# A change to a kernel

A Trainium2 kernel in Tile. Each change is traced through the code before it is run; then its result is given, and at the end why.

## The inputs

From the reference program:

~~~python
D_MODEL = 1024
BATCH = 1
SEQ = 2048
DEPTH = 1
GRID_W = 64
CTX_LEN = 256
D_INNER = 2 * D_MODEL
BRANCH_W = D_INNER // 4
RG_W = BRANCH_W
RG_HEADS = 8
RG_HD = RG_W // RG_HEADS
RG_CONV = 4
RG_C = 8.0
SC_W = BRANCH_W
SC_CONV = 3
FN_W = BRANCH_W
FN_GROUPS = 4
FN_GD = FN_W // FN_GROUPS
SSD_W = BRANCH_W
SSD_HD = 64
SSD_HEADS = SSD_W // SSD_HD
SSD_GROUPS = 2
SSD_STATE = 64
SSD_CONV = 4
SSD_CHUNK = 128
SSD_XBC = SSD_W + 2 * SSD_GROUPS * SSD_STATE
SSD_DT = 2 * SSD_HEADS
CONV4_PAD = (2, 1)
NORM_EPS = 1e-6
COL_WIDTHS = (RG_W, SSD_XBC, SSD_DT, RG_W, SSD_W, SC_W, SC_W, SC_W, SC_W, FN_W, FN_W)
SCAN_COLS = RG_W + SSD_XBC + SSD_DT
IN_COLS = sum(COL_WIDTHS)
kernel_name = "hybrid_rglru_conv_fourier_ssd_block"
_first_inputs = setup_inputs
_narrow_inputs = setup_inputs
~~~

The reference program's inputs, by name, type and shape:

~~~text
x: float32 [1, 2048, 1024]
c: float32 [1, 1024]
ctx: float32 [1, 256, 1024]
c_ctx: float32 [1024]
ada_w: float32 [1, 1024, 3072]
ada_b: float32 [1, 3072]
norm_w: float32 [1, 1024]
w_in: float32 [1, 1024, 5392]
w_out: float32 [1, 2048, 1024]
rg_conv_w: float32 [1, 4, 512]
rg_conv_b: float32 [1, 512]
rg_gate_a_w: float32 [1, 2, 8, 64, 64]
rg_gate_a_b: float32 [1, 2, 512]
rg_gate_x_w: float32 [1, 2, 8, 64, 64]
rg_gate_x_b: float32 [1, 2, 512]
rg_lambda: float32 [1, 2, 512]
sc_conv_w: float32 [1, 3, 512]
ssd_conv_w: float32 [1, 4, 768]
ssd_conv_b: float32 [1, 768]
ssd_dt_bias: float32 [1, 2, 8]
ssd_a_log: float32 [1, 2, 8]
ssd_d: float32 [1, 8]
ssd_norm_w: float32 [1, 512]
final_norm_w: float32 [1024]
~~~

## The kernel

This version passes the check below. Parts that the changes do not touch are left out, as marked.

~~~python
from contextlib import ExitStack
import numpy as np
import concourse.bass as bass
import concourse.tile as tile
from concourse import mybir
F32 = mybir.dt.float32
F32R = mybir.dt.float32r
BF16 = mybir.dt.bfloat16
AF = mybir.ActivationFunctionType
ALU = mybir.AluOpType
MUL, ADD, SUB, MIN, MAX = ALU.mult, ALU.add, ALU.subtract, ALU.min, ALU.max
T = 2048
TC = 256
D = 1024
EPS = 1e-6
NF = 258
C_NW, C_ADA, C_RGW, C_RGB = 0, 8, 24, 40
C_GA, C_GX, C_LAM, C_SCW = 44, 52, 60, 68
C_SSW, C_SSB, NCOL = 80, 104, 114
C_SNW = 110
B_RGX, B_XBC, B_RGG, B_SCB, B_SCC, B_SCX, B_SCG, B_FNG = 0, 4, 10, 14, 18, 22, 26, 30
NAMES = ["x", "ctx", "cc", "ada", "adag", "adabg", "cols", "wblk", "wz", "wfT", "wout",
         "gw", "dtb", "alog", "ssdd", "fnw",
         "ident", "maskf", "maskb", "ftab", "ctab", "alt"]
def constants():
    k = {}
    k["ident"] = np.eye(128, dtype=np.float32)
    r = np.arange(128)
    k["maskf"] = (r[None, :] >= r[:, None]).astype(np.float32)
# ... lines 30 to 38 left out
    for par in range(2):
        for w in range(4):
# ... lines 41 to 44 left out
            si[ph % 1024 == 0] = 0.0
            tabs.append(np.stack([co, si]).astype(np.float32))
    k["ctab"] = np.ascontiguousarray(np.stack(tabs).reshape(8, 2, 128, 2, NF).transpose(3, 0, 1, 2, 4))
    k["alt"] = np.where(f % 2 == 0, 1.0, -1.0).astype(np.float32)[None]
    return k
def fn_order():
    p0 = [g * 128 + k for g in range(4) for k in range(64)]
    q0 = [g * 128 + (64 if k == 0 else 128 - k) for g in range(4) for k in range(64)]
    return np.array(p0 + q0)
def layout(x, c, ctx, c_ctx, ada_w, ada_b, norm_w, w_in, w_out, rg_conv_w, rg_conv_b, rg_gate_a_w, rg_gate_a_b,
           rg_gate_x_w, rg_gate_x_b, rg_lambda, sc_conv_w, ssd_conv_w, ssd_conv_b, ssd_dt_bias, ssd_a_log, ssd_d,
           ssd_norm_w, final_norm_w):
    a = {}
    ca = np.ascontiguousarray
    a["x"] = ca(x[0])
    a["ctx"] = ca(ctx[0])
    a["cc"] = ca(np.stack([c[0].reshape(8, 128).T, c_ctx.reshape(8, 128).T], -1))
    a["ada"] = ca(ada_w[0][:, :2048].reshape(4, 2, 128, 2048).transpose(0, 2, 1, 3))
    a["adag"] = ca(ada_w[0][:, 2048:].reshape(8, 128, 1024))
    a["adabg"] = ca(ada_b[0][None, 2048:])
    def col(v):
        return v.reshape(-1, 128).T
    parts = [col(norm_w[0]), col(ada_b[0][:2048])]
    parts += [col(rg_conv_w[0][k]) for k in range(4)] + [col(rg_conv_b[0])]
# ... lines 69 to 71 left out
    parts += [col(ssd_conv_w[0][k]) for k in range(4)] + [col(ssd_conv_b[0]), col(ssd_norm_w[0])]
    a["cols"] = ca(np.concatenate(parts, 1))
    w = w_in[0]
    rgx, xbc, dtc = w[:, 0:512], w[:, 512:1280], w[:, 1280:1296]
    rgg, z = w[:, 1296:1808], w[:, 1808:2320]
    scb, scc, scx, scg = (w[:, 2320 + 512 * i:2832 + 512 * i] for i in range(4))
    fnx, fng = w[:, 4368:4880], w[:, 4880:5392]
    perm = fn_order()
    blocks = np.concatenate([rgx, xbc, rgg, scb, scc, scx, scg, fng[:, perm]], 1)
    nb = blocks.shape[1] // 128
    a["wblk"] = ca(blocks.reshape(8, 128, nb, 128).transpose(2, 1, 0, 3))
    wz = np.concatenate([z[:, :256], dtc, z[:, 256:]], 1)
    a["wz"] = ca(wz.reshape(8, 128, 528))
    a["wfT"] = ca(fnx.reshape(1024, 4, 128).transpose(1, 2, 0))
    wo = w_out[0]
    wo = np.concatenate([wo[:1024], wo[1024:1536][perm], wo[1536:]], 0)
    a["wout"] = ca(wo.reshape(16, 128, 1024))
    gw = np.zeros((128, 2, 2, 4, 128), np.float32)
    for d in range(2):
        for j, g in enumerate((rg_gate_a_w, rg_gate_x_w)):
            for hd in range(8):
                b, o = hd // 2, 64 * (hd % 2)
                gw[o:o + 64, d, j, b, o:o + 64] = g[0, d, hd]
    a["gw"] = gw
    a["dtb"] = ca(ssd_dt_bias[0].reshape(1, 16))
    a["alog"] = ca(ssd_a_log[0].reshape(1, 16))
    a["ssdd"] = ca(ssd_d[0].reshape(1, 8))
# ... lines 99 to 101 left out
def build(tc, A, out):
# ... lines 103 to 105 left out
    def pool_of(name, side=None, bufs=1):
        return tc.tile_pool(name=name, bufs=bufs, side=side, reuse_waits="tile")
    def f32(ap):
        return ap.bitcast(F32)
    def ld(dst, src):
        return nc.sync.dma_start(out=dst, in_=src)
    st = ld
    def copy_hi(dst, src):
        act.activation(dst, src, AF.Copy)
    def mm3(ps, wh, wl, xh, xl, start, stop):
        pe.matmul(ps, wh, xh, start=start, stop=False)
        pe.matmul(ps, wh, xl, start=False, stop=False)
        pe.matmul(ps, wl, xh, start=False, stop=stop)
    def softplus(pl, x, n, dst, scale_in=1.0, tag=None, bufs=None):
        t = [pl.tile([128, n], F32, name=f"sp{i}", tag=tag or f"sp{i}", bufs=bufs) for i in range(4)]
        y, e, s, p = t
        dve.tensor_scalar(y, x, scale_in, None, MUL)
        dve.scalar_tensor_tensor(e, y, -1.0, y, MUL, MAX)
        act.activation(e, e, AF.Exp, scale=-1.0)
        dve.tensor_scalar(s, e, 2.0, None, ADD)
        dve.reciprocal(s, s)
# ... lines 127 to 132 left out
        dve.tensor_scalar(y, y, 0.0, None, MAX)
        dve.scalar_tensor_tensor(dst, p, 2.0, y, MUL, ADD)
    es = ExitStack()
    cst = es.enter_context(pool_of("cst", left))
    hp = es.enter_context(pool_of("hp", left))
    ps = es.enter_context(tc.tile_pool(name="ps", bufs=1, space=bass.MemoryType.PSUM))
    dr = es.enter_context(tc.tile_pool(name="dr", bufs=1, space=bass.MemoryType.DRAM))
    def bank(tag):
        return ps.tile([128, 512], F32, name="ps_" + tag, tag=tag, bufs=2)
    nbank = [0]
    def mbank(four):
        nbank[0] += 1
        return bank("tr" if four and nbank[0] % 2 else "mm")
    def H16(name, dt=F32R, shape=(8, 512)):
        return hp.tile([128, *shape], dt, name=name, tag="H16", bufs=8)
    def one(name):
        return cst.tile([128, 1], F32, name=name, tag=name, bufs=4)
    ident = cst.tile([128, 128], F32, name="ident")
    cols = cst.tile([128, NCOL], F32, name="cols")
    cc = cst.tile([128, 8, 2], F32, name="cc")
    sil = cst.tile([128, 8, 2], F32, name="sil")
    ld(cc, A["cc"])
    ld(cols, A["cols"])
    ld(ident, A["ident"])
    th0 = cst.tile([128, 8, 2], F32, name="th0")
    act.activation(th0, cc, AF.Tanh, scale=0.5)
    dve.scalar_tensor_tensor(sil, th0, 1.0, cc, ADD, MUL)
    dve.tensor_scalar(sil, sil, 0.5, None, MUL)
    mhalf = cst.tile([128, 1], F32, name="mhalf")
    dve.memset(mhalf, -0.5)
    ssw = cst.tile([128, 30], F32, name="ssw")
    dve.tensor_scalar(ssw, cols[:, C_SSW:C_SSW + 30], 0.5, None, MUL)
    scw = cst.tile([128, 12], F32, name="scw")
    dve.tensor_scalar(scw, cols[:, C_SCW:C_SCW + 12], 0.5, None, MUL)
    gsc = cst.tile([128, 16], F32, name="gsc")
    dve.tensor_scalar(gsc, cols[:, C_GA:C_GA + 16], 0.5, None, MUL)
    wpe = ExitStack()
    wp = wpe.enter_context(pool_of("wp", left))
    def split(hi, lo, raw, eng):
        copy_hi(hi, raw)
        eng.tensor_tensor(lo, raw, f32(hi), SUB)
    wcount = [0]
    def wload(b):
        i = wcount[0] % 2
        wcount[0] += 1
        hi = wp.tile([128, 8, 128], F32R, name="whi", tag=f"whi{i}")
        lo = wp.tile([128, 8, 128], F32R, name="wlo", tag=f"wlo{i}")
        for j in range(2):
            raw = wp.tile([128, 4, 128], F32, name="wraw", tag="wraw", bufs=1)
            ld(raw, A["wblk"][b][:, 4 * j:4 * j + 4])
            split(hi[:, 4 * j:4 * j + 4], lo[:, 4 * j:4 * j + 4], raw, (pool, dve)[j])
        return hi, lo
    def proj(w, hh, hl, n=512, four=True):
        p = mbank(four)
        for k in range(8):
            mm3(p[:, :n], w[0][:, k], w[1][:, k], hh[:, k, :], hl[:, k, :], k == 0, k == 7)
        return p
    p1 = ExitStack()
    qw = p1.enter_context(pool_of("qw", right))
    q1 = p1.enter_context(pool_of("q1", right))
    qe = p1.enter_context(pool_of("qe", right))
    def xload(src):
        xt = q1.tile([128, 1024], F32, name="xt", tag="xt", bufs=4)
        ld(xt, src)
        return xt
    def norm_rows(xt):
        junk = q1.tile([128, 1024], BF16, name="junk")
        ss, rs = one("ss"), one("rs")
        act.activation(junk, xt, AF.Square, accum_out=ss)
        dve.tensor_scalar(rs, ss, 1.0 / D, EPS, MUL, ADD)
        pool.tensor_tensor(rs, rs, mhalf, ALU.pow)
        dve.tensor_scalar(xt, xt, rs, None, MUL)
        return xt
    sil4 = cst.tile([128, 8, 4], F32R, name="sil4")
    copy_hi(sil4[:, :, 0:2], sil)
    dve.tensor_tensor(sil4[:, :, 2:4], sil, f32(sil4[:, :, 0:2]), SUB)
    aps = [bank("ba"), bank("bb"), bank("ba"), bank("bb")]
    ars = [H16(f"adar{q}", F32, (2, 2048)) for q in range(4)]
    for q in range(4):
        for j in range(2):
            ld(ars[q][:, j], A["ada"][q, :, j])
    for q in range(4):
        ar = ars[q]
        ah, al = H16(f"adah{q}", F32R, (2, 2048)), H16(f"adal{q}", F32R, (2, 2048))
        for j in range(2):
            split(ah[:, j], al[:, j], ar[:, j], dve)
        for j in range(2):
            k = 2 * q + j
            for n in range(4):
                c = slice(512 * n, 512 * (n + 1))
                pe.matmul(aps[n][0:4, :], sil4[:, k], ah[:, j, c], start=(k == 0), stop=False)
                pe.matmul(aps[n][0:2, :], sil4[:, k, 0:2], al[:, j, c], start=False, stop=(k == 7))
    xcs = [norm_rows(xload(A["ctx"][128 * j:128 * (j + 1), :])) for j in range(2)]
    arow = hp.tile([4, 2048], F32, name="arow", tag="H16", bufs=8)
    for n in range(4):
        if n % 2:
            act.activation(arow[:, 512 * n:512 * (n + 1)], aps[n][0:4, :], AF.Copy)
        else:
            dve.tensor_copy(arow[:, 512 * n:512 * (n + 1)], aps[n][0:4, :])
    apt = bank("ba")
    for j in range(16):
        pe.transpose(apt[:, 4 * j:4 * j + 4], arow[:, 128 * j:128 * (j + 1)], ident[0:4, 0:4])
    mod = cst.tile([128, 2, 16], F32, name="mod")
    for who in range(2):
        av = apt[:, 0:64].rearrange("p (j w) -> p w j", w=4)
        dve.tensor_tensor(mod[:, who], av[:, who], cols[:, C_ADA:C_ADA + 16], ADD)
        dve.tensor_tensor(mod[:, who], mod[:, who], av[:, 2 + who], ADD)
        dve.scalar_tensor_tensor(mod[:, who, 8:16], mod[:, who, 8:16], 1.0, cols[:, C_NW:C_NW + 8], ADD, MUL)
    def to_h(xts, who, hi, lo):
        n = 128 * len(xts)
        for k in range(8):
            tp = bank("tr")
            for j, xt in enumerate(xts):
                pe.transpose(tp[:, 128 * j:128 * (j + 1)], xt[:, 128 * k:128 * (k + 1)], ident)
            sc, sh = mod[:, who, 8 + k:9 + k], mod[:, who, k:k + 1]
            act.activation(hi[:, k, :], tp[:, :n], AF.Identity, bias=sh, scale=sc)
            hr = q1.tile([128, 512], F32, name="hr", tag="hr", bufs=2)
            dve.tensor_scalar(hr[:, :n], tp[:, :n], sc, sh, MUL, ADD)
            (pool, dve)[k % 2].tensor_tensor(lo[:, k, :], hr[:, :n], f32(hi[:, k, :]), SUB)
    raw_d = [dr.tile([128, T + 3], F32, name=f"raw_d{i}") for i in range(4)]
    rawc_d = [dr.tile([128, TC + 3], F32, name=f"rawc_d{i}") for i in range(4)]
    zero = cst.tile([128, 3], F32, name="zero")
    dve.memset(zero, 0.0)
    u_d = [dr.tile([128, T], F32, name=f"u_d{i}") for i in range(4)]
    xsb_d = [dr.tile([4, 128, 640], F32, name=f"xsb_d{i}") for i in range(4)]
    xsbc_d = dr.tile([2, 128, 640], F32, name="xsbc_d")
    bt_d = dr.tile([128, T], F32, name="bt_d")
    ct_d = dr.tile([128, T], F32, name="ct_d")
    z_d = [dr.tile([128, 512], F32, name=f"z_d{i}") for i in range(16)]
    ycat = [dr.tile([16, 128, 512], F32, name=f"ycat{i}") for i in range(4)]
    yfn_d = [dr.tile([128, T], F32, name=f"yfn_d{i}") for i in range(4)]
    hf_d = [dr.tile([128, T], F32, name=f"hf_d{i}") for i in range(4)]
    gate_d = dr.tile([1, 1024], F32, name="gate_d")
    cst_d = [dr.tile([128, 128], F32, name=f"cst_d{d}") for d in range(2)]
    hb_d = [dr.tile([128, 256], F32, name=f"hb_d{i}") for i in range(16)]
    def conv_silu(pl, b, projs, n, emit, nb=3):
        wc = [ssw[:, 6 * k + b:6 * k + b + 1] for k in range(4)]
        bc = ssw[:, 24 + b:25 + b]
        prev = None
        nt = len(projs)
        def finish(i, raw):
            u = pl.tile([128, n], F32, name="cu", tag="cu", bufs=nb)
            th = pl.tile([128, n], F32, name="cth", tag="cth", bufs=(nb + 1) // 2)
            act.activation(u[:, :n], raw[:, 2:2 + n], AF.Identity, bias=bc, scale=wc[2])
            for k in (0, 1, 3):
                dve.scalar_tensor_tensor(u[:, :n], raw[:, k:k + n], wc[k], u[:, :n], MUL, ADD)
            act.activation(th[:, :n], u[:, :n], AF.Tanh)
            dve.scalar_tensor_tensor(u[:, :n], th[:, :n], 1.0, u[:, :n], ADD, MUL)
            emit(i, u)
        for i, pf in enumerate(projs):
            p = pf()
            raw = pl.tile([128, n + 3], F32, name="craw", tag="craw", bufs=nb)
            act.activation(raw[:, 2:2 + n], p[:, :n], AF.Copy)
            if i == 0:
                pool.memset(raw[:, 0:2], 0.0)
            else:
                dve.tensor_copy(raw[:, 0:2], prev[:, n:n + 2])
                dve.tensor_copy(prev[:, n + 2:n + 3], raw[:, 2:3])
                finish(i - 1, prev)
            if i == nt - 1:
                pool.memset(raw[:, n + 2:n + 3], 0.0)
                finish(i, raw)
            prev = raw
    def xbc_emit(pl, b, ctx):
        m = 2 if ctx else 4
        def emit(tt, u):
            if not ctx and b >= 4:
                st((bt_d, ct_d)[b - 4][:, 512 * tt:512 * tt + 512], u)
            if b == 5:
                return
            tp = bank("bb" if ctx else "tr")
            for j in range(m):
                pe.transpose(tp[:, 128 * j:128 * (j + 1)], u[:, 128 * j:128 * (j + 1)], ident)
            tv = pl.tile([128, 128 * m], F32, name="tv", tag="tv", bufs=1 if ctx else 2)
            dve.tensor_copy(tv[:, :128 * m], tp[:, :128 * m])
            dst = xsbc_d if ctx else xsb_d[tt]
            st(dst[:, :, 128 * b:128 * (b + 1)].rearrange("c t n -> t c n"),
               tv[:, :128 * m].rearrange("t (c n) -> t c n", n=128))
        return emit
    hc = H16("hc", F32R, (2, 8, 256))
    hch, hcl = hc[:, 0], hc[:, 1]
    to_h(xcs, 1, hch, hcl)
    def pad(blk):
        st(raw_d[blk][:, 0:2], zero[:, 0:2])
        st(raw_d[blk][:, T + 2:T + 3], zero[:, 0:1])
        st(rawc_d[blk][:, 0:2], zero[:, 0:2])
        st(rawc_d[blk][:, TC + 2:TC + 3], zero[:, 0:1])
    def rgx(w, blk, hh, hl, n, dst):
        p = proj(w, hh, hl, n, False)
        ev = qe.tile([128, 512], F32, name="ev", tag="ev", bufs=2)
        dve.tensor_copy(ev[:, :n], p[:, :n])
        st(dst, ev[:, :n])
    h_hi, h_lo = [], []
    def make_h(tt):
        xts = [norm_rows(xload(A["x"][512 * tt + 128 * j:512 * tt + 128 * (j + 1), :])) for j in range(4)]
        h_hi.append(H16(f"h_hi{tt}"))
        h_lo.append(H16(f"h_lo{tt}"))
        to_h(xts, 0, h_hi[tt], h_lo[tt])
    def rgx_main(tt, blk, w):
        rgx(w, blk, h_hi[tt], h_lo[tt], 512, raw_d[blk][:, 2 + 512 * tt:514 + 512 * tt])
    def rgx_ctx(blk, w):
        rgx(w, blk, hch, hcl, TC, rawc_d[blk][:, 2:TC + 2])
    wr = []
    for b in range(3):
        hi = qw.tile([128, 8, 128], F32R, name="whi", tag="whi", bufs=3)
        lo = qw.tile([128, 8, 128], F32R, name="wlo", tag="wlo", bufs=3)
        raw = q1.tile([128, 8, 128], F32, name="wraw", tag="xt", bufs=4)
        ld(raw, A["wblk"][b])
        split(hi, lo, raw, pool)
        wr.append((hi, lo))
    rgx_ctx(0, wr[0])
    rgx_ctx(1, wr[1])
    dtw = q1.tile([128, 2, 8, 16], F32R, name="dtw")
    dtf = q1.tile([128, 8, 16], F32, name="dtf")
    ld(dtf, A["wz"][:, :, 256:272].rearrange("k p n -> p k n"))
    split(dtw[:, 0], dtw[:, 1], dtf, pool)
    dtr = cst.tile([128, 18, 16], F32, name="dtr")
    p = bank("mm")
    for k in range(8):
        mm3(p[0:16, :TC], dtw[:, 0, k], dtw[:, 1, k], hch[:, k], hcl[:, k], k == 0, k == 7)
    ev = qe.tile([128, 512], F32, name="ev", tag="ev", bufs=2)
    dve.tensor_copy(ev[0:16, :TC], p[0:16, :TC])
    p = bank("tr")
    for c in range(2):
        pe.transpose(p[:, 16 * c:16 * c + 16], ev[0:16, 128 * c:128 * c + 128], ident[0:16, 0:16])
    dve.tensor_copy(dtr[:, 0:2], p[:, 0:32].rearrange("p (c q) -> p c q", c=2))
    make_h(0)
    with pool_of("qc", right) as qc:
        def xbc_ctx(b):
            w = wload(B_XBC + b)
            conv_silu(qc, b, [lambda: proj(w, hch, hcl, TC, False)], TC, xbc_emit(qc, b, True), 1)
        rgx_ctx(2, wr[2])
        rgx_ctx(3, wload(3))
        rgx_main(0, 0, wr[0])
        make_h(1)
        rgx_main(0, 1, wr[1])
        xbc_ctx(0)
        rgx_main(0, 2, wr[2])
        xbc_ctx(1)
        rgx_main(1, 0, wr[0])
        make_h(2)
        rgx_main(1, 1, wr[1])
        xbc_ctx(2)
        rgx_main(1, 2, wr[2])
        xbc_ctx(3)
        xbc_ctx(4)
        rgx_main(2, 0, wr[0])
    for blk in range(4):
        pad(blk)
    make_h(3)
    rgx_main(2, 1, wr[1])
    rgx_main(2, 2, wr[2])
    for blk in range(3):
        rgx_main(3, blk, wr[blk])
    w = wload(3)
    for tt in range(4):
        rgx_main(tt, 3, w)
    p1.close()
    spl = cst.tile([128, 8], F32, name="spl")
    softplus(cst, cols[:, C_LAM:C_LAM + 8], 8, spl, -1.0)
    lam = cst.tile([128, 2, 8], F32, name="lam")
    for i, m in enumerate((-4.0, 4.0)):
        dve.tensor_scalar(lam[:, i], spl, m, None, MUL)
    rgp = ExitStack()
    rg = rgp.enter_context(pool_of("rg", right))
    NR = 512
    def r2(name):
        return rg.tile([128, 2, NR + 4], F32, name=name, tag=name, bufs=2 if name in ("r_u", "r_e") else 1)
    def rg_pair(us, n):
        u, e2 = r2("r_u"), r2("r_e")
        al = slice(us[0][1], us[-1][1] + 1)
        for blk, d, g, src, conv, keep, init in us:
            if conv:
                ld(e2[:, d, :n + 3], src)
                wc = [cols[:, C_RGW + 4 * k + blk:C_RGW + 4 * k + blk + 1] for k in range(4)]
                dve.tensor_scalar(u[:, d, :n], e2[:, d, 2:2 + n], wc[2], cols[:, C_RGB + blk:C_RGB + blk + 1], MUL, ADD)
                for k in (0, 1, 3):
                    dve.scalar_tensor_tensor(u[:, d, :n], e2[:, d, k:k + n], wc[k], u[:, d, :n], MUL, ADD)
                if keep is not None:
                    st(keep, u[:, d, :n])
            else:
                ld(u[:, d, :n], src)
        ua = u[:, al, :n]
        uh = rg.tile([128, 2, NR], F32R, name="uh", tag="uh", bufs=1)
        ul = rg.tile([128, 2, NR], F32R, name="ul", tag="ul", bufs=1)
# ... lines 418 to 437 left out
        act.activation(ea, ea, AF.Sqrt, scale=1.0 / 16)
        for blk, d, *_ in us:
            (dve, pool)[d].tensor_tensor(v[:, d, :n], v[:, d, :n], e2[:, d, :n], MUL)
        for blk, d, g, src, conv, keep, init in us:
# ... lines 442 to 445 left out
    def rg_gates(blk, d):
        g = r2("r_u")[:, 0, 0:256].rearrange("p (j n) -> p j n", j=2)
        ld(g, A["gw"][:, d, :, blk])
        gh = rg.tile([128, 2, 128], F32R, name="gh", tag=f"gh{d}")
        gl = rg.tile([128, 2, 128], F32R, name="gl", tag=f"gl{d}")
        split(gh, gl, g, pool)
        return gh, gl
    hs = cst.tile([128, 2, 4], F32, name="hs")
    dve.memset(hs, 0.0)
    NU = T // NR
    for blk in range(4):
# ... lines 457 to 459 left out
        for i in range(NU):
            us, spans = [], []
            for d, t in enumerate((i, NU - 1 - i)):
                s = slice(NR * t, NR * t + NR)
                spans.append(s)
                if 2 * i < NU:
                    us.append((blk, d, gts[d], raw_d[blk][:, NR * t:NR * t + NR + 3], True, u_d[blk][:, s], init[d]))
                else:
                    us.append((blk, d, gts[d], u_d[blk][:, s], False, None, init[d]))
            v, spare = rg_pair(us, NR)
            if 2 * i >= NU:
                for d in range(2):
                    ld(spare[:, d, :NR], hf_d[blk][:, spans[d]])
                pool.tensor_tensor(v[:, :, :NR], v[:, :, :NR], spare[:, :, :NR], ADD)
            for d in range(2):
                st(hf_d[blk][:, spans[d]], v[:, d, :NR])
    rgp.close()
    with pool_of("qz", left) as qz:
        for half in range(2):
            wzs = []
            i = (wcount[0] + half) % 2
            wh3, wl3 = (wp.tile([128, 3, 264], F32R, name=f"wz_{n}", tag=f"w{n}{i}") for n in ("hi", "lo"))
            for k in range(8):
                if k < 3:
                    raw = wp.tile([128, 264], F32, name="wz_raw", tag="wraw", bufs=1)
                    wh, wl = wh3[:, k], wl3[:, k]
                else:
                    raw = qz.tile([128, 264], F32, name="wz_raw", tag="wz_raw", bufs=3)
                    i = (5 * half + k - 3) % 8
                    wh = qz.tile([128, 264], F32R, name="wz_hi", tag=f"wz_hi{i}")
                    wl = qz.tile([128, 264], F32R, name="wz_lo", tag=f"wz_lo{i}")
                ld(raw, A["wz"][k, :, 264 * half:264 * half + 264])
                split(wh, wl, raw, (pool, dve)[k % 2])
                wzs.append((wh, wl))
            for b in range(16):
                hh, hl = h_hi[b // 4], h_lo[b // 4]
                s = slice(128 * (b % 4), 128 * (b % 4) + 128)
                zp = mbank(True)
                for k in range(8):
                    mm3(zp[:, :264], hh[:, k, s], hl[:, k, s], *wzs[k], k == 0, k == 7)
                zt = qz.tile([128, 256], F32, name="zt", tag="zt", bufs=1)
                o = 8 * half
                act.activation(zt, zp[:, o:o + 256], AF.Copy)
                dve.tensor_copy(dtr[:, 2 + b, o:o + 8], zp[:, 256 * (1 - half):256 * (1 - half) + 8])
                st(z_d[b][:, 256 * half:256 * half + 256], zt)
    with pool_of("q2", left) as q2:
        for b in range(6):
            w = wload(B_XBC + b)
            conv_silu(q2, b, [lambda tt=tt: proj(w, h_hi[tt], h_lo[tt], 512, False) for tt in range(4)], 512, xbc_emit(q2, b, False))
    def c16(t):
        return t.rearrange("p (c q) -> p c q", q=16)
    def c28(t):
        return t.rearrange("p (c d h) -> p c d h", d=2, h=8)
    def bc(ap, n):
        return ap[:, :, None].to_broadcast([128, 8, n])
    def h64(t):
        return t.rearrange("p (h q) -> p h q", q=64)
    PK = {n: slice(288 * i, 288 * i + 288) for i, n in enumerate(("dt", "cs", "wgt", "ecs"))}
    PK["dec"] = slice(1152, 1152 + 144)
    NPK = 1296
    def dec_of(pk):
        return pk[:, PK["dec"]].rearrange("p (c d h) -> p c d h", d=2, h=4)
    def weigh(xw, xs, w):
        pool.tensor_tensor(h64(xw), h64(xs[:, 0:512]), bc(w, 64), MUL)
        return xw
    def states(xs, xw):
        p = bank("ba")
        for g in range(2):
            pe.matmul(p[64 * g:64 * g + 64, 0:256], xs[:, 512 + 64 * g:576 + 64 * g], xw[:, 256 * g:256 * g + 256],
                      start=True, stop=True)
        return p
    def advance(new, old, p, dec):
        dve.tensor_tensor(h64(new), h64(old), dec[:, :, None].to_broadcast([128, 4, 64]), MUL)
        dve.tensor_tensor(new, new, p[:, 0:256], ADD)
    pk_d = dr.tile([128, NPK], F32, name="pk_d")
    hf0_d = dr.tile([128, 256], F32, name="hf0_d")
    with pool_of("sp", right) as sp:
        maskf = sp.tile([128, 128], F32, name="maskf")
        maskb = sp.tile([128, 128], F32, name="maskb")
        ld(maskf, A["maskf"])
        ld(maskb, A["maskb"])
        rowb = sp.tile([128, 32], F32, name="rowb")
        ld(rowb[:, 0:16], A["dtb"].partition_broadcast(128))
        ld(rowb[:, 16:32], A["alog"].partition_broadcast(128))
        def t1(name):
            return sp.tile([128, 288], F32, name=name, tag="t1", bufs=8)
        pk = sp.tile([128, NPK], F32, name="pk")
# ... lines 547 to 578 left out
        def step(src, c, d, cur):
            xs = sp.tile([128, 640], F32, name="xs", tag="xs", bufs=3)
            ld(xs, src)
            xw = sp.tile([128, 512], F32, name="xw", tag="xw", bufs=3)
            p = states(xs, weigh(xw, xs, c28(wgt)[:, c, d]))
            nxt = sp.tile([128, 256], F32, name="hst", tag="hst", bufs=3)
            if cur is None:
                dve.tensor_copy(nxt, p[:, 0:256])
            else:
                advance(nxt, cur, p, dec_of(pk)[:, c, d])
            return nxt
        for n in range(2):
            s = slice(512 * n, 512 * (n + 1))
            p = bank("bb")
            for k in range(8):
                g3 = [sp.tile([128, 512], t, name=f"gst{i}", tag=f"gst{i}", bufs=2 if i == 0 else 1)
# ... lines 595 to 598 left out
            gr = sp.tile([1, 512], F32, name="gr", tag="gr")
# ... lines 600 to 609 left out
    zsp = [dr.tile([8, 128, n], F32, name=f"zsp{n}") for n in (260, 256)]
    znd = dr.tile([1, 260], F32, name="znd")
    f4 = ExitStack()
    fo = f4.enter_context(pool_of("fo", right))
    ft = fo.tile([128, 129], F32, name="ft")
    ld(ft, A["ftab"])
    for kind in range(2):
# ... lines 617 to 619 left out
        for k in range(8):
            wt = fo.tile([128, 4, 128], F32, name="wft", tag="wft", bufs=2)
# ... lines 622 to 626 left out
            wh.append(fo.tile([128, 260], F32R, name="wfh", tag=f"wfh{k}"))
            wl.append(fo.tile([128, 260], F32R, name="wfl", tag=f"wfl{k}"))
# ... lines 629 to 632 left out
        for par in range(2):
            for w in range(4):
# ... lines 635 to 638 left out
                for kh in range(2):
                    ks = slice(4 * kh, 4 * kh + 4)
                    f = fo.tile([128, 4, 128], F32, name="fold", tag="f", bufs=2)
                    fl = fo.tile([128, 4, 128], F32, name="foldl", tag="fl", bufs=1)
# ... lines 643 to 655 left out
                    fh = fo.tile([128, 4, 128], F32R, name="fh", tag="fh", bufs=2)
                    fr = fo.tile([128, 4, 128], F32R, name="fr", tag="fr", bufs=2)
# ... lines 658 to 663 left out
                zt = fo.tile([128, 260], F32, name="zt", tag="zt", bufs=2)
                act.activation(zt[:, :nk], zps[:, :nk], AF.Copy)
                st(zsp[kind][4 * par + w], zt[:, :nk])
        if kind == 0:
# ... lines 668 to 672 left out
            zt = fo.tile([128, 260], F32, name="zt", tag="zt", bufs=2)
# ... lines 674 to 677 left out
    altf = fz.tile([1, 2 * NF], F32, name="altf")
    ld(altf, A["alt"])
    alt = fz.tile([1, 2 * NF], F32R, name="alt")
    copy_hi(alt, altf)
    znf = fz.tile([1, 260], F32, name="znf")
    ld(znf, znd)
    zn = fz.tile([1, 2, 260], F32R, name="zn")
    split(zn[:, 0], zn[:, 1], znf, dve)
    def e1(name, parts=128):
        return fz.tile([128, NF], F32, name=name, tag="e1", bufs=12)
    for ft_ in range(2):
        acc = {}
        for kind in range(2):
            nk = 260 if kind == 0 else 256
            for par in range(2):
                units = [0, 1] + ([2] if kind == 0 else [])
                pp = [bank(t) for t in ("ba", "bb", ("ba", "bb")[par])[:len(units)]]
                for w in range(4):
                    i = 4 * par + w
                    zr = fz.tile([128, nk], F32, name="zr", tag="zr", bufs=2)
                    ld(zr, zsp[kind][i])
                    zz = fz.tile([128, 2, nk], F32R, name="zz", tag="zz", bufs=3)
                    split(zz[:, 0], zz[:, 1], zr, dve)
                    cr = fz.tile([128, NF], F32, name="cr", tag="cr", bufs=2)
                    ld(cr, A["ctab"][ft_, i, kind])
                    ct = fz.tile([128, 2, NF], F32R, name="ct", tag="ct", bufs=3)
# ... lines 704 to 724 left out
        lo1 = 1 if ft_ == 0 else 0
        def put(dst, t, m, fwd_at, n, lo=0):
            st(dst[:, fwd_at:fwd_at + n - lo], t[:m, lo:n])
        for un in range(2):
# ... lines 729 to 734 left out
            P, Q = yfn_d[un], yfn_d[2 + un]
# ... lines 736 to 766 left out
        for g in range(4):
            Q = yfn_d[2 + g // 2]
# ... lines 769 to 779 left out
    maskf = sd.tile([128, 128], F32, name="maskf2")
    maskb = sd.tile([128, 128], F32, name="maskb2")
    ld(maskf, A["maskf"])
    ld(maskb, A["maskb"])
    pk = sd.tile([128, 3, 256], F32, name="pk2")
# ... lines 785 to 787 left out
    wdec = sd.tile([128, 192], F32, name="wdec")
# ... lines 789 to 792 left out
    dskip = sd.tile([128, 8], F32, name="dskip")
    ld(dskip, A["ssdd"].partition_broadcast(128))
    def d2(name, shape=(512,), tag=None, bufs=1):
        return sd.tile([128, *shape], F32, name=name, tag=tag or name, bufs=bufs)
    def hin_of(c):
        t = sd.tile([128, 512], F32, name="hin", tag="hin", bufs=2)
        ld(t[:, 256:512], hb_d[c])
        return t
# ... lines 801 to 803 left out
    def ssd_head(c):
        hin = hins[c]
        xs = sd.tile([128, 640], F32, name="xs", tag="xs", bufs=2)
        ld(xs, xsb_d[c // 4][c % 4])
        bt = sd.tile([128, 128], F32, name="bt", tag="bt", bufs=1)
        ld(bt, bt_d[:, 128 * c:128 * (c + 1)])
        ct = sd.tile([128, 2, 128], F32, name="cct", tag="cct", bufs=1)
        for i in range(2):
            ld(ct[64 * i:64 * i + 64], ct_d[:, 128 * c:128 * (c + 1)].rearrange("(g p) t -> p g t", g=2))
        ch, cl = (sd.tile([128, 2, 128], F32R, name=n, tag=n) for n in ("ch", "cl"))
# ... lines 814 to 828 left out
        for g in range(2):
# ... lines 830 to 832 left out
            hs = sd.tile([128, 512], F32R, name="hs", tag="hs")
# ... lines 834 to 844 left out
        for g in range(2):
            hd = slice(4 * g, 4 * g + 4)
            cs2 = []
            for d in range(2):
                ci = sd.tile([128, 4, 128], F32, name="ci", tag="ci", bufs=3)
# ... lines 850 to 875 left out
        act.activation(tz, z, AF.Tanh, scale=0.5)
# ... lines 877 to 884 left out
        tp = bank("bb")
# ... lines 886 to 891 left out
    def ssd_chunk(c):
        if c == 0:
            ssd_head(0)
        if c < 15:
            ssd_head(c + 1)
        ssd_tail(c)
    NEARLY = 2
# ... lines 899 to 902 left out
    def gate(p, pl):
        tg = pl.tile([128, 512], F32, name="tg", tag="tg", bufs=2)
        act.activation(tg, p, AF.Tanh, scale=0.5)
        dve.scalar_tensor_tensor(tg, tg, 1.0, p, ADD, MUL)
        return tg
    def scv(name):
        return q3.tile([128, 512], F32, name=name, tag="scv", bufs=6)
# ... lines 910 to 912 left out
        for tt in range(4):
# ... lines 914 to 919 left out
        for tt in range(4):
# ... lines 921 to 930 left out
        for tt in range(4):
# ... lines 932 to 934 left out
        for tt in range(4):
# ... lines 936 to 939 left out
    def rggate(blk):
        w = wload(B_RGG + blk)
        for tt in range(4):
            y = scv("gy")
            ld(y, hf_d[blk][:, 512 * tt:512 * (tt + 1)])
            p = proj(w, h_hi[tt], h_lo[tt])
            sg = gate(p, q3)
            pool.tensor_tensor(y, y, sg, MUL)
            st(ycat[tt][blk], y)
    for cb in range(4):
        shortconv(cb)
    for blk in range(4):
        rggate(blk)
    p3.close()
    wo_hi, wo_lo = [], []
    def oproj(b, op_, q, yr, yhl):
        tt, o = b // 4, 128 * (b % 4)
        ld(yr, ycat[tt][4 * q:4 * q + 4, :, o:o + 128].rearrange("b c t -> c b t"))
        split(yhl[:, 0], yhl[:, 1], yr, dve)
        for j in range(4):
            for n in range(2):
                s = slice(512 * n, 512 * (n + 1))
                pe.matmul(op_[n], yhl[:, 0, j], wo_hi[q][:, j, s], start=(q == 0 and j == 0), stop=False)
                pe.matmul(op_[n], yhl[:, 0, j], wo_lo[q][:, j, s], start=False, stop=False)
                pe.matmul(op_[n], yhl[:, 1, j], wo_hi[q][:, j, s], start=False, stop=(q == 3 and j == 3))
    with pool_of("qr", left) as qr, pool_of("q5", left) as q5:
        def fngate(w, j, tt):
            y = q5.tile([128, 512], F32, name="gy", tag="gy", bufs=2)
            ld(y, yfn_d[j][:, 512 * tt:512 * (tt + 1)])
            p = proj(w, h_hi[tt], h_lo[tt])
            sg = gate(p, q5)
            pool.tensor_tensor(y, y, sg, MUL)
            st(ycat[tt][8 + j], y)
        for j in range(3):
# ... lines 974 to 977 left out
        free = wcount[0] % 2
        for tt in range(4):
            fngate(w, 3, tt)
            hi, lo = H16(f"wo_hi{tt}", F32R, (4, 1024)), H16(f"wo_lo{tt}", F32R, (4, 1024))
            for j in range(4):
                if (4 * tt + j) % 3 < 2:
                    r = qr.tile([128, 1024], F32, name="wo_raw", tag="wo_raw", bufs=2)
                else:
                    r = wp.tile([128, 1024], F32, name="wo_raw", tag=f"wlo{free}")
                ld(r, A["wout"][4 * tt + j])
                if tt < 3:
                    split(hi[:, j], lo[:, j], r, dve)
                else:
                    nw = cols[:, C_SNW + j:C_SNW + j + 1]
                    act.activation(hi[:, j], r, AF.Copy, scale=nw)
                    dve.scalar_tensor_tensor(lo[:, j], r, nw, f32(hi[:, j]), MUL, SUB)
            wo_hi.append(hi)
            wo_lo.append(lo)
        op0 = [bank("mm"), bank("tr")]
        for q in range(4):
            yr = wp.tile([128, 4, 128], F32, name="oyr", tag="wraw", bufs=1)
            yhl = wp.tile([128, 2, 4, 128], F32R, name="oyhl",
                          tag=(f"whi{free}", f"whi{1 - free}", f"wlo{1 - free}", f"whi{free}")[q])
            oproj(0, op0, q, yr, yhl)
    wpe.close()
    with pool_of("qy", right) as qy, pool_of("q6", left) as q6:
        fnw = q6.tile([128, 1024], F32, name="fnw")
        ld(fnw, A["fnw"].partition_broadcast(128))
        gate_b = q6.tile([128, 1024], F32, name="gate_b")
        ld(gate_b, gate_d.partition_broadcast(128))
        for b in range(16):
            if b + NEARLY < 16:
                ssd_chunk(b + NEARLY)
            op_ = op0 if b == 0 else [bank("mm"), bank("tr")]
            xr = q6.tile([128, 1024], F32, name="xr", tag="xr", bufs=2)
            ld(xr, A["x"][128 * b:128 * (b + 1), :])
            for q in range(4 if b else 0):
                yr = qy.tile([128, 4, 128], F32, name="oyr", tag="oyr", bufs=3)
                yhl = qy.tile([128, 2, 4, 128], F32R, name="oyhl", tag="oyhl", bufs=2)
                oproj(b, op_, q, yr, yhl)
            ss = cst.tile([128, 2], F32, name="ss2", tag="ss2", bufs=4)
# ... lines 1019 to 1031 left out
def kernel(**inputs):
    import concourse.bacc as _bacc
    from concourse.bass_utils import run_bass_kernel_spmd as _run
    arrays = layout(**{k: np.asarray(v) for k, v in inputs.items()})
    nc = _bacc.Bacc("TRN2", target_bir_lowering=False, num_devices=1)
    aps = {n: nc.dram_tensor(n, arrays[n].shape, mybir.dt.from_np(arrays[n].dtype), kind="ExternalInput").ap()
           for n in NAMES}
    out = nc.dram_tensor("out", (T, D), F32, kind="ExternalOutput").ap()
    with tile.TileContext(nc, schedule_with_timeline_sim=True) as tc:
        build(tc, aps, out)
    r = _run(nc, [{n: arrays[n] for n in NAMES}], core_ids=[0])
    return r.results[0]["out"].reshape(1, T, D)
~~~

## The check

Each version is built for the chip and then run in the instruction-level simulator with its race detector on. The run must end, and the outputs must be finite and agree with the reference within bounds. A version can fail by a data race, a semaphore race, a deadlock, NaN or inf, wrong values, a read of memory that it has not written, or a refusal by the build. The simulator fills memory that was never written with NaN and refuses most reads of bytes that still belong to an earlier tile. Tile gives a tile its slot at its first write; tiles of one tag take their slots in the order in which the code first writes them, while other ready work may be reordered; a deadlock over slots is found when the kernel is built. The race detector takes semaphore waits and drains, with what follows from them, as order. Queue order serves between TensorE's matmuls and transposes, except in the row-tile case below; on another engine it does not order a compute instruction's write after an earlier compute instruction's read, whatever the distance. It also counts as data races, when nothing orders them, two engines on one PSUM bank and 32-partition quadrant, reads included; two matmuls from different row tiles of one tiling mode into one bank and quadrant; and two Pool instructions in which different Q7 cores both read or both write the same 16 partitions, the cores being counted from each operand's start partition. A wait on an engine's compute instruction covers its earlier compute instructions. Most reads of SBUF or PSUM bytes last written under another tensor's name are refused, padding included.

## Change 1, to the kernel above

~~~diff
--- before.py
+++ after.py
@@ -59,7 +59,7 @@
     a["x"] = ca(x[0])
     a["ctx"] = ca(ctx[0])
     a["cc"] = ca(np.stack([c[0].reshape(8, 128).T, c_ctx.reshape(8, 128).T], -1))
-    a["ada"] = ca(ada_w[0][:, :2048].reshape(4, 2, 128, 2048).transpose(0, 2, 1, 3))
+    a["ada"] = ca(ada_w[0][:, :2048].reshape(8, 128, 2, 8, 128).transpose(3, 1, 0, 2, 4).reshape(8, 128, 8, 256))
     a["adag"] = ca(ada_w[0][:, 2048:].reshape(8, 128, 1024))
     a["adabg"] = ca(ada_b[0][None, 2048:])
     def col(v):
@@ -143,8 +143,8 @@
     def mbank(four):
         nbank[0] += 1
         return bank("tr" if four and nbank[0] % 2 else "mm")
-    def H16(name, dt=F32R, shape=(8, 512)):
-        return hp.tile([128, *shape], dt, name=name, tag="H16", bufs=8)
+    def H16(name, slot, dt=F32R, shape=(8, 512)):
+        return hp.tile([128, *shape], dt, name=name, tag=f"H{slot}")
     def one(name):
         return cst.tile([128, 1], F32, name=name, tag=name, bufs=4)
     ident = cst.tile([128, 128], F32, name="ident")
@@ -206,49 +206,48 @@
     sil4 = cst.tile([128, 8, 4], F32R, name="sil4")
     copy_hi(sil4[:, :, 0:2], sil)
     dve.tensor_tensor(sil4[:, :, 2:4], sil, f32(sil4[:, :, 0:2]), SUB)
-    aps = [bank("ba"), bank("bb"), bank("ba"), bank("bb")]
-    ars = [H16(f"adar{q}", F32, (2, 2048)) for q in range(4)]
-    for q in range(4):
+    adab = cst.tile([128, 8, 2], F32, name="adab")
+    dve.tensor_copy(adab[:, :, 0], cols[:, C_ADA:C_ADA + 8])
+    dve.tensor_scalar(adab[:, :, 1], cols[:, C_ADA + 8:C_ADA + 16], 1.0, None, ADD)
+    apt = bank("bb")
+    mod = [cst.tile([128, 2, 2], F32, name=f"mod{k}") for k in range(8)]
+    def ada_load(ars, k):
+        if k % 2 == 0:
+            ars.append(H16(f"adar{k}", 2 + (k // 2) % 2, F32, (2, 8, 256)))
+        for i in range(2):
+            ld(ars[k // 2][:, k % 2, 4 * i:4 * i + 4], A["ada"][k, :, 4 * i:4 * i + 4])
+    def ada_block(ar, k):
+        hl = H16(f"ada{k}", 4 + k % 3, F32R, (2, 8, 256))
+        pa = bank("ba")
+        for i in range(2):
+            s4 = slice(4 * i, 4 * i + 4)
+            copy_hi(hl[:, 0, s4], ar[:, s4])
+            for j, eng in ((0, dve), (1, pool)):
+                r = slice(4 * i + 3 * j, 4 * i + 3 + j)
+                eng.tensor_tensor(hl[:, 1, r], ar[:, r], f32(hl[:, 0, r]), SUB)
+            for j in range(4 * i, 4 * i + 4):
+                pe.matmul(pa[0:4, :256], sil4[:, j], hl[:, 0, j], start=(j == 0), stop=False)
+            for j in range(4 * i, 4 * i + 4):
+                pe.matmul(pa[0:2, :256], sil4[:, j, 0:2], hl[:, 1, j], start=False, stop=(j == 7))
+        arow = q1.tile([4, 256], F32, name="arow", tag="arow", bufs=2)
+        dve.tensor_copy(arow, pa[0:4, :256])
         for j in range(2):
-            ld(ars[q][:, j], A["ada"][q, :, j])
-    for q in range(4):
-        ar = ars[q]
-        ah, al = H16(f"adah{q}", F32R, (2, 2048)), H16(f"adal{q}", F32R, (2, 2048))
-        for j in range(2):
-            split(ah[:, j], al[:, j], ar[:, j], dve)
-        for j in range(2):
-            k = 2 * q + j
-            for n in range(4):
-                c = slice(512 * n, 512 * (n + 1))
-                pe.matmul(aps[n][0:4, :], sil4[:, k], ah[:, j, c], start=(k == 0), stop=False)
-                pe.matmul(aps[n][0:2, :], sil4[:, k, 0:2], al[:, j, c], start=False, stop=(k == 7))
-    xcs = [norm_rows(xload(A["ctx"][128 * j:128 * (j + 1), :])) for j in range(2)]
-    arow = hp.tile([4, 2048], F32, name="arow", tag="H16", bufs=8)
-    for n in range(4):
-        if n % 2:
-            act.activation(arow[:, 512 * n:512 * (n + 1)], aps[n][0:4, :], AF.Copy)
-        else:
-            dve.tensor_copy(arow[:, 512 * n:512 * (n + 1)], aps[n][0:4, :])
-    apt = bank("ba")
-    for j in range(16):
-        pe.transpose(apt[:, 4 * j:4 * j + 4], arow[:, 128 * j:128 * (j + 1)], ident[0:4, 0:4])
-    mod = cst.tile([128, 2, 16], F32, name="mod")
-    for who in range(2):
-        av = apt[:, 0:64].rearrange("p (j w) -> p w j", w=4)
-        dve.tensor_tensor(mod[:, who], av[:, who], cols[:, C_ADA:C_ADA + 16], ADD)
-        dve.tensor_tensor(mod[:, who], mod[:, who], av[:, 2 + who], ADD)
-        dve.scalar_tensor_tensor(mod[:, who, 8:16], mod[:, who, 8:16], 1.0, cols[:, C_NW:C_NW + 8], ADD, MUL)
-    def to_h(xts, who, hi, lo):
+            pe.transpose(apt[:, 8 * k + 4 * j:8 * k + 4 * j + 4], arow[:, 128 * j:128 * (j + 1)], ident[0:4, 0:4])
+        av = apt[:, 8 * k:8 * k + 8].rearrange("p (j w) -> p w j", w=4)
+        m = mod[k]
+        dve.tensor_tensor(m, av[:, 0:2], adab[:, k, None, :].to_broadcast([128, 2, 2]), ADD)
+        dve.tensor_tensor(m, m, av[:, 2:4], ADD)
+        dve.tensor_scalar(m[:, :, 1], m[:, :, 1], cols[:, C_NW + k:C_NW + k + 1], None, MUL)
+    def to_h(xts, who, hi, lo, k):
         n = 128 * len(xts)
-        for k in range(8):
-            tp = bank("tr")
-            for j, xt in enumerate(xts):
-                pe.transpose(tp[:, 128 * j:128 * (j + 1)], xt[:, 128 * k:128 * (k + 1)], ident)
-            sc, sh = mod[:, who, 8 + k:9 + k], mod[:, who, k:k + 1]
-            act.activation(hi[:, k, :], tp[:, :n], AF.Identity, bias=sh, scale=sc)
-            hr = q1.tile([128, 512], F32, name="hr", tag="hr", bufs=2)
-            dve.tensor_scalar(hr[:, :n], tp[:, :n], sc, sh, MUL, ADD)
-            (pool, dve)[k % 2].tensor_tensor(lo[:, k, :], hr[:, :n], f32(hi[:, k, :]), SUB)
+        tp = bank("tr")
+        for j, xt in enumerate(xts):
+            pe.transpose(tp[:, 128 * j:128 * (j + 1)], xt[:, 128 * k:128 * (k + 1)], ident)
+        sc, sh = mod[k][:, who, 1:2], mod[k][:, who, 0:1]
+        act.activation(hi[:, k, :], tp[:, :n], AF.Identity, bias=sh, scale=sc)
+        hr = q1.tile([128, 512], F32, name="hr", tag="hr", bufs=2)
+        dve.tensor_scalar(hr[:, :n], tp[:, :n], sc, sh, MUL, ADD)
+        (pool, dve)[k % 2].tensor_tensor(lo[:, k, :], hr[:, :n], f32(hi[:, k, :]), SUB)
     raw_d = [dr.tile([128, T + 3], F32, name=f"raw_d{i}") for i in range(4)]
     rawc_d = [dr.tile([128, TC + 3], F32, name=f"rawc_d{i}") for i in range(4)]
     zero = cst.tile([128, 3], F32, name="zero")
@@ -309,37 +308,61 @@
             st(dst[:, :, 128 * b:128 * (b + 1)].rearrange("c t n -> t c n"),
                tv[:, :128 * m].rearrange("t (c n) -> t c n", n=128))
         return emit
-    hc = H16("hc", F32R, (2, 8, 256))
-    hch, hcl = hc[:, 0], hc[:, 1]
-    to_h(xcs, 1, hch, hcl)
     def pad(blk):
         st(raw_d[blk][:, 0:2], zero[:, 0:2])
         st(raw_d[blk][:, T + 2:T + 3], zero[:, 0:1])
         st(rawc_d[blk][:, 0:2], zero[:, 0:2])
         st(rawc_d[blk][:, TC + 2:TC + 3], zero[:, 0:1])
-    def rgx(w, blk, hh, hl, n, dst):
-        p = proj(w, hh, hl, n, False)
+    def rgx_out(p, n, dst):
         ev = qe.tile([128, 512], F32, name="ev", tag="ev", bufs=2)
         dve.tensor_copy(ev[:, :n], p[:, :n])
         st(dst, ev[:, :n])
+    def rgx(w, blk, hh, hl, n, dst):
+        rgx_out(proj(w, hh, hl, n, False), n, dst)
     h_hi, h_lo = [], []
-    def make_h(tt):
-        xts = [norm_rows(xload(A["x"][512 * tt + 128 * j:512 * tt + 128 * (j + 1), :])) for j in range(4)]
-        h_hi.append(H16(f"h_hi{tt}"))
-        h_lo.append(H16(f"h_lo{tt}"))
-        to_h(xts, 0, h_hi[tt], h_lo[tt])
+    def x_of(tt):
+        return [xload(A["x"][512 * tt + 128 * j:512 * tt + 128 * (j + 1), :]) for j in range(4)]
+    def make_h(tt, xts=None):
+        h_hi.append(H16(f"h_hi{tt}", 2 * tt))
+        h_lo.append(H16(f"h_lo{tt}", 2 * tt + 1))
+        if xts is None:
+            xts = [norm_rows(t) for t in x_of(tt)]
+            for k in range(8):
+                to_h(xts, 0, h_hi[tt], h_lo[tt], k)
+    def raw_at(tt, blk):
+        return raw_d[blk][:, 2 + 512 * tt:514 + 512 * tt]
     def rgx_main(tt, blk, w):
-        rgx(w, blk, h_hi[tt], h_lo[tt], 512, raw_d[blk][:, 2 + 512 * tt:514 + 512 * tt])
+        rgx(w, blk, h_hi[tt], h_lo[tt], 512, raw_at(tt, blk))
     def rgx_ctx(blk, w):
         rgx(w, blk, hch, hcl, TC, rawc_d[blk][:, 2:TC + 2])
-    wr = []
+    ars, wr = [], []
+    ada_load(ars, 0)
+    x0 = x_of(0)
+    wraw = H16("wraw", 7, F32, (3, 8, 128))
+    for k in range(1, 8):
+        ada_load(ars, k)
+        if k <= 3:
+            ld(wraw[:, k - 1], A["wblk"][k - 1])
+    for t in x0:
+        norm_rows(t)
+    make_h(0, x0)
     for b in range(3):
-        hi = qw.tile([128, 8, 128], F32R, name="whi", tag="whi", bufs=3)
-        lo = qw.tile([128, 8, 128], F32R, name="wlo", tag="wlo", bufs=3)
-        raw = q1.tile([128, 8, 128], F32, name="wraw", tag="xt", bufs=4)
-        ld(raw, A["wblk"][b])
-        split(hi, lo, raw, pool)
-        wr.append((hi, lo))
+        wr.append(tuple(qw.tile([128, 8, 128], F32R, name=n, tag=n, bufs=3) for n in ("whi", "wlo")))
+    acc = [bank("mm"), bank("mm"), bank("bb")]
+    for k in range(8):
+        ada_block(ars[k // 2][:, k % 2], k)
+        to_h(x0, 0, h_hi[0], h_lo[0], k)
+        if k < 3:
+            split(*wr[k], wraw[:, k], pool)
+        for b in range(3):
+            mm3(acc[b], wr[b][0][:, k], wr[b][1][:, k], h_hi[0][:, k], h_lo[0][:, k], k == 0, k == 7)
+    for b in range(3):
+        rgx_out(acc[b], 512, raw_at(0, b))
+    hc = H16("hc", 7, F32R, (2, 8, 256))
+    hch, hcl = hc[:, 0], hc[:, 1]
+    xcs = [norm_rows(xload(A["ctx"][128 * j:128 * (j + 1), :])) for j in range(2)]
+    for k in range(8):
+        to_h(xcs, 1, hch, hcl, k)
     rgx_ctx(0, wr[0])
     rgx_ctx(1, wr[1])
     dtw = q1.tile([128, 2, 8, 16], F32R, name="dtw")
@@ -356,31 +379,27 @@
     for c in range(2):
         pe.transpose(p[:, 16 * c:16 * c + 16], ev[0:16, 128 * c:128 * c + 128], ident[0:16, 0:16])
     dve.tensor_copy(dtr[:, 0:2], p[:, 0:32].rearrange("p (c q) -> p c q", c=2))
-    make_h(0)
+    make_h(1)
     with pool_of("qc", right) as qc:
         def xbc_ctx(b):
             w = wload(B_XBC + b)
             conv_silu(qc, b, [lambda: proj(w, hch, hcl, TC, False)], TC, xbc_emit(qc, b, True), 1)
         rgx_ctx(2, wr[2])
         rgx_ctx(3, wload(3))
-        rgx_main(0, 0, wr[0])
-        make_h(1)
-        rgx_main(0, 1, wr[1])
+        rgx_main(1, 0, wr[0])
         xbc_ctx(0)
-        rgx_main(0, 2, wr[2])
+        rgx_main(1, 1, wr[1])
+        make_h(2)
         xbc_ctx(1)
-        rgx_main(1, 0, wr[0])
-        make_h(2)
-        rgx_main(1, 1, wr[1])
+        rgx_main(1, 2, wr[2])
         xbc_ctx(2)
-        rgx_main(1, 2, wr[2])
         xbc_ctx(3)
+        rgx_main(2, 0, wr[0])
         xbc_ctx(4)
-        rgx_main(2, 0, wr[0])
+        rgx_main(2, 1, wr[1])
     for blk in range(4):
         pad(blk)
     make_h(3)
-    rgx_main(2, 1, wr[1])
     rgx_main(2, 2, wr[2])
     for blk in range(3):
         rgx_main(3, blk, wr[blk])
@@ -497,11 +516,11 @@
                 zp = mbank(True)
                 for k in range(8):
                     mm3(zp[:, :264], hh[:, k, s], hl[:, k, s], *wzs[k], k == 0, k == 7)
-                zt = qz.tile([128, 256], F32, name="zt", tag="zt", bufs=1)
+                zt = qz.tile([128, 264], F32, name="zt", tag="zt", bufs=2)
                 o = 8 * half
-                act.activation(zt, zp[:, o:o + 256], AF.Copy)
-                dve.tensor_copy(dtr[:, 2 + b, o:o + 8], zp[:, 256 * (1 - half):256 * (1 - half) + 8])
-                st(z_d[b][:, 256 * half:256 * half + 256], zt)
+                act.activation(zt, zp[:, 0:264], AF.Copy)
+                pool.tensor_copy(dtr[:, 2 + b, o:o + 8], zt[:, 256 * (1 - half):256 * (1 - half) + 8])
+                st(z_d[b][:, 256 * half:256 * half + 256], zt[:, o:o + 256])
     with pool_of("q2", left) as q2:
         for b in range(6):
             w = wload(B_XBC + b)
@@ -978,7 +997,7 @@
         free = wcount[0] % 2
         for tt in range(4):
             fngate(w, 3, tt)
-            hi, lo = H16(f"wo_hi{tt}", F32R, (4, 1024)), H16(f"wo_lo{tt}", F32R, (4, 1024))
+            hi, lo = H16(f"wo_hi{tt}", 2 * tt, F32R, (4, 1024)), H16(f"wo_lo{tt}", 2 * tt + 1, F32R, (4, 1024))
             for j in range(4):
                 if (4 * tt + j) % 3 < 2:
                     r = qr.tile([128, 1024], F32, name="wo_raw", tag="wo_raw", bufs=2)
~~~

### Trace

1. Hunks in order.
- `layout`: `a["ada"]` becomes [8,128,8,256], ordered by output block k.
- `H16`: takes a slot; tags H0..H7, with one buffer each from the pool default.
- Ada part: new `adab`, `apt` in a "bb" bank, eight `mod{k}` tiles, `ada_load` (H2/H3), `ada_block` (H4/H5/H6, bank "ba", `arow` in q1 with 2 buffers). `to_h` handles one k per call.
- Projection start: the old hc, weights and `make_h(0)` go. In their place come `x0`, `wraw` in H7, `wr`, and `acc` = two "mm" banks and one "bb". An interleaved k loop follows, then `hc` in H7 and the context rows.
- Order of `rgx_main`/`xbc_ctx`/`make_h`: shifted, as tt=0 blocks 0 to 2 now come from `acc`.
- z part: `zt` [128,264] with 2 buffers, ACT copy of 264 columns, Pool copy into `dtr`.
- `wo_hi`/`wo_lo`: slots 2tt, 2tt+1.

2. Does the ada layout match its use? `reshape(8,128,2,8,128)` names (kin, p, j, kout, n). `transpose(3,1,0,2,4)` gives (kout, p, kin, j, n), hence [8,128,8,256]. `ada_load` reads `A["ada"][k, :, 4*i:4*i+4]`, four kin planes of 256 columns, into `ars[k // 2][:, k % 2, 4i:4i+4]`. Column half j=0 is shift block k and j=1 is scale block k. `adab[:, k, 0]` is the shift bias (cols 8 to 15) and `adab[:, k, 1]` is the scale bias plus 1. The final multiply by `cols[:, C_NW + k]` gives (1+scale)*norm_w. This equals the old value.

3. Split coverage in `ada_block`: for i=0, `r` is 0:3 on DVE (j=0) and 3:4 on Pool (j=1); for i=1 it is 4:7 and 7:8. All eight planes of `hl[:, 1]` are written before the second matmul group reads them. `start` is set only at j=0 of the four-row matmuls and `stop` at j=7 of the two-row ones. The bank is private to the call.

4. Does `apt` disturb `acc[2]`? Both carry tag "bb" with bufs=2, so they hold two different banks. PSUM tag totals stay mm 2, tr 2, ba 2, bb 2. The transposes into `apt[:, 8k+4j...]` for a later k clear only has_written bits of that bank, and transposed data of earlier k stays; nothing accumulates there. DVE reads of `apt` against later PE writes are same-bank pairs that Tile serializes. This closes.

5. Slots. H2: adar0, adar4, h_hi1. H3: adar2, adar6, h_lo1. H4: ada0, ada3, ada6, h_hi2. H5: ada1, ada4, ada7, h_lo2. H6: ada2, ada5, h_hi3. H7: wraw, hc, h_lo3. Each is at most 2*8*256*4 = 16384 bytes, the old size.

6. Do the loads of k=4..7, written before any `ada_block`, block the work that frees H2? `adar4` waits for the readers of `adar0`, which are `ada_block` 0 and 1. Their inputs are adar0, `sil4`, H4/H5 and a "ba" bank. The wraw loads belong to k=1..3 and stand before the adar4 load on the sync queue, and the x loads stand earlier still. `ada_block` 2 and 3 free H3 likewise. So these loads form no cycle with their own consumers.

7. Now the interleaved loop. `wr.append(tuple(qw.tile([128, 8, 128], ...)))` only names three hi/lo pairs; nothing is written. The writes are `if k < 3: split(*wr[k], wraw[:, k], pool)`. Here `wraw[:, k]` is the whole [8,128] weight block k, and `split` fills `wr[k]` over all eight input planes.
The reads are `for b in range(3): mm3(acc[b], wr[b][0][:, k], wr[b][1][:, k], ...)`. Does every read have a writer in front of it?
- k=0: `split` has written `wr[0]`. b=0 reads `wr[0][:, 0]`, written. b=1 reads `wr[1][0][:, 0]` and `wr[1][1][:, 0]`, while `split(*wr[1])` stands in trip k=1. b=2 reads `wr[2]`, whose split stands in trip k=2.
- k=1: `wr[0]` and `wr[1]` written; b=2 reads `wr[2][:, 1]`, still unwritten.
- k=2: all three written. Trips 3 and 7 read written planes.

8. Could the index k mean an input plane in the split instead, so that each trip writes plane k of all blocks? The load is `ld(wraw[:, k - 1], A["wblk"][k - 1])`, and `A["wblk"][b]` is indexed by output block first. `wraw` has shape (3, 8, 128). So k in `split(*wr[k], wraw[:, k])` is the output block, and the question closes against the code.

9. Can reordering rescue it? The later write of `wr[1]` follows the read in program order, so Tile records it as write after read and must keep the matmul first. The matmuls of k=0, b=1 and b=2 have no producer. `qw` tiles take their slots at first write, so these reads even precede the slot. `whi` and `wlo` with 3 buffers in `qw` have no earlier tile of the same name and tag to supply the data. Whatever bytes are found are unwritten (NaN) or another tile's.

10. Remaining places. x0: four xt tiles fill the four buffers; the context loads follow their last transposes. `hc` in H7 follows the last split of `wraw`; `h_lo3` follows `xbc_ctx(4)`. After `make_h(0, x0)`, later calls append tt=1, 2, 3 in order, and `raw_at(0, b)` for b=0..2 is stored by `rgx_out`; block 3 of tt=0 comes from the last loop. Coverage is complete.

11. z part: half 0 holds z in 0:256 and dt in 256:264; half 1 holds dt in 0:8 and z in 8:264. `o` = 0 or 8 and `256 * (1 - half)` match. Pool reads SBUF `zt`, not PSUM, as the Trainium skill's PSUM page requires for GpSimd. The extra 1088 bytes in qz are small; the whole total cannot be formed from the printed lines.

12. Weighing: the one fault found is certain on every schedule. The matmuls of trips k=0 (b=1, 2) and k=1 (b=2) read weights before any instruction writes them. A NaN in `acc` would only be its consequence, and the refusal should come at the read itself. A report as a slot deadlock at build is a lesser possibility. The forecast is a read of never-written memory.

Verdict before the run: it reads memory that it has not written, or goes out of bounds (chance of passing: 3 in 100).

### Result

The version read memory that it had not written, or went out of bounds.

~~~text
RuntimeError: Attempt to read data for sbuf tensor whi_246 (id: 53) accessed memory that's uninitialized
~~~

## Trying a fix

Step 7 found this fault: `whi_246` in the message is a `whi` tile of `wr`, read by `mm3` in trip `k=0` before its split. The repair must write plane `k` of all three blocks before that trip's matmuls; splitting there retains the interleaving.

~~~diff
--- before.py
+++ after.py
@@ -353,7 +353,6 @@
         ada_block(ars[k // 2][:, k % 2], k)
         to_h(x0, 0, h_hi[0], h_lo[0], k)
-        if k < 3:
-            split(*wr[k], wraw[:, k], pool)
         for b in range(3):
+            split(wr[b][0][:, k], wr[b][1][:, k], wraw[:, b, k], pool)
             mm3(acc[b], wr[b][0][:, k], wr[b][1][:, k], h_hi[0][:, k], h_lo[0][:, k], k == 0, k == 7)
     for b in range(3):
~~~

Each `mm3` now follows the split of exactly the planes it reads, and eight trips cover all planes needed by later calls. The raw loads precede the `adar4` load, so they wait on no later ada block. `wraw` now keeps H7 until trip 7, still before `hc`. No tile grows. The remaining risk is a second fault in the later reordered work, which this early stop hid; the visible slots and banks look sound. Chance of passing: 88 in 100.

The patched version passed the check.

The pass confirms that the per-plane `split` cures the fault and that nothing behind it fails the check; the patched version was not run on a chip. Trip 0 now needs all three `wraw` loads, three whole-block splits become 24 plane splits, and `hc` must wait for trip 7's splits to release H7. The interleaving stays. No other printed place shows the slip, and no run tested the other hunks alone.

## Why change 1 failed

A matmul's read of a tile needs a write of the same bytes before it in program order. Tile builds order from accesses already traced, so a split written later becomes a write after that read and cannot supply it. The rule comes from the check and its message. A chip would be harmed too (not run): stale SBUF bytes would enter the sums for blocks 1 and 2 that `rgx_out` stores. The original kernel was protected because each block was loaded, split and appended to `wr` before any `rgx` call.

The trace in hindsight. The forecast was right, and by the real cause. Step 7 decided it by setting the output block index of the split against the input plane index of the matmul; step 8 closed the other reading of `k` with `A["wblk"][k - 1]`. The refusal came at the read, as step 12 expected, and not as its lesser possibility of a slot deadlock. The patched version's pass agrees, in the simulator, with what steps 4, 6 and 10 concluded, though it holds H7 for `wraw` until trip 7 instead of trip 2; its build settles the memory total that step 11 left open.

To carry over. When a contraction loop is interleaved with preparing its weights, check whether the shared index means an output block in the preparation and an input plane in the matmul; write out the trips, trip 0 first, for every accumulator and find each operand's earlier writer.
